# A change to a kernel

A Trainium2 kernel in Tile for eight cores. Each change is traced through the code before it is run; then its result is given, and at the end why.

## The reference

~~~python
import jax, jax.numpy as jnp
from jax import lax
import numpy as np
D_MODEL = 2048
BATCH = 1
SEQ = 256
DEPTH = 1
CHUNK = 64
N_META = 16
ATT_HEADS = 16
ATT_HEAD_DIM = 128
ATT_WIDTH = ATT_HEADS * ATT_HEAD_DIM
CONV_WIDTH = D_MODEL
CONV_GROUPS = 16
CONV_K = 3
Q_BLOCK = 128
EPS = 1e-6
_IN_SIZES = (ATT_WIDTH, ATT_WIDTH, ATT_WIDTH, ATT_HEADS, ATT_WIDTH,
             CONV_WIDTH, CONV_WIDTH, CONV_WIDTH, CONV_WIDTH, D_MODEL, D_MODEL)
N_IN = 4 * ATT_WIDTH + ATT_HEADS + 4 * CONV_WIDTH + 2 * D_MODEL
kernel_name = "fox_shortconv_gated_hybrid_block"
def _split_points():
    pts, acc = [], 0
    for s in _IN_SIZES[:-1]:
        acc += s
        pts.append(acc)
    return pts
def rmsnorm(x, g):
    xf = x.astype(jnp.float32)
    y = xf * lax.rsqrt(jnp.mean(xf * xf, axis=-1, keepdims=True) + EPS)
    return (y * g.astype(jnp.float32)).astype(x.dtype)
def forgetting_attention(q, k, v, log_f):
    b, l, h, dh = q.shape
    nb = l // Q_BLOCK
    c = jnp.cumsum(log_f, axis=1).transpose(0, 2, 1)
    scale = dh ** -0.5
    kpos = jnp.arange(l)
    q_blocks = q.reshape(b, nb, Q_BLOCK, h, dh).transpose(1, 0, 3, 2, 4)
    c_blocks = c.reshape(b, h, nb, Q_BLOCK).transpose(2, 0, 1, 3)
    starts = jnp.arange(nb) * Q_BLOCK
    def one_block(args):
        q_blk, c_blk, start = args
        s = jnp.einsum('bhqd,bkhd->bhqk', q_blk, k).astype(jnp.float32) * scale
        s = s + (c_blk[..., None] - c[:, :, None, :])
        qpos = start + jnp.arange(Q_BLOCK)
        causal = kpos[None, :] <= qpos[:, None]
        p = jax.nn.softmax(jnp.where(causal, s, -jnp.inf), axis=-1)
        return jnp.einsum('bhqk,bkhd->bqhd', p.astype(v.dtype), v)
    out = lax.map(one_block, (q_blocks, c_blocks, starts))
    return out.transpose(1, 0, 2, 3, 4).reshape(b, l, h * dh)
def short_conv(u, w):
    l = u.shape[1]
    up = jnp.pad(u, ((0, 0), (CONV_K - 1, 0), (0, 0)))
    out = up[:, 0:l] * w[0]
    for j in range(1, CONV_K):
        out = out + up[:, j:j + l] * w[j]
    return out
def hybrid_layer(x, norm_g, w_in, b_f, conv_w, w_att_o, w_conv_o, w_out):
    b, l, _ = x.shape
    h = rmsnorm(x, norm_g)
    proj = jnp.einsum('bld,dn->bln', h, w_in)
    (q, k, v, f_logit, z_att, u, gate_b, gate_c, z_conv,
     m_att, m_conv) = jnp.split(proj, _split_points(), axis=-1)
    heads = lambda t: t.reshape(b, l, ATT_HEADS, ATT_HEAD_DIM)
    log_f = jax.nn.log_sigmoid((f_logit + b_f).astype(jnp.float32))
    o_att = forgetting_attention(heads(q), heads(k), heads(v), log_f)
    y_att = jnp.einsum('blc,cd->bld', o_att * jax.nn.silu(z_att), w_att_o)
    o_conv = gate_b * short_conv(gate_c * u, conv_w)
    y_conv = jnp.einsum('blc,cd->bld', o_conv * jax.nn.silu(z_conv), w_conv_o)
    merged = jax.nn.sigmoid(m_att) * y_att + jax.nn.sigmoid(m_conv) * y_conv
    return x + jnp.einsum('bld,de->ble', merged, w_out)
def setup_float32(seed: int = 0) -> dict:
    key = jax.random.key(0)
    ks = jax.random.split(key, 11)
    f32 = jnp.float32
    x = jax.random.normal(ks[0], (BATCH, SEQ, D_MODEL), f32)
    meta_tokens = jax.random.normal(ks[1], (N_META, D_MODEL), f32)
    norm_gain = 1.0 + 0.01 * jax.random.normal(ks[2], (DEPTH, D_MODEL), f32)
    w_in = jax.random.normal(ks[3], (DEPTH, D_MODEL, N_IN), f32) * D_MODEL ** -0.5
    b_f = (jnp.linspace(1.0, 6.0, ATT_HEADS, dtype=f32)[None, :]
           + 0.1 * jax.random.normal(ks[4], (DEPTH, ATT_HEADS), f32))
    conv_w = jax.random.normal(ks[5], (DEPTH, CONV_K, CONV_WIDTH), f32) * CONV_K ** -0.5
    w_att_o = jax.random.normal(ks[6], (DEPTH, ATT_WIDTH, D_MODEL), f32) * ATT_WIDTH ** -0.5
    w_conv_o = jax.random.normal(ks[7], (DEPTH, CONV_WIDTH, D_MODEL), f32) * CONV_WIDTH ** -0.5
    w_out = jax.random.normal(ks[8], (DEPTH, D_MODEL, D_MODEL), f32) * D_MODEL ** -0.5
    final_gain = 1.0 + 0.01 * jax.random.normal(ks[9], (D_MODEL,), f32)
    return {"x": x, "meta_tokens": meta_tokens, "norm_gain": norm_gain, "w_in": w_in,
            "b_f": b_f, "conv_w": conv_w, "w_att_o": w_att_o, "w_conv_o": w_conv_o,
            "w_out": w_out, "final_gain": final_gain}
def reference_float32(x, meta_tokens, norm_gain, w_in, b_f, conv_w, w_att_o, w_conv_o, w_out, final_gain):
    b = x.shape[0]
    l_real = N_META + x.shape[1]
    l_pad = -(-l_real // Q_BLOCK) * Q_BLOCK
    meta = jnp.broadcast_to(meta_tokens.astype(x.dtype)[None], (b, N_META, D_MODEL))
    hdn = jnp.concatenate([meta, x], axis=1)
    hdn = jnp.pad(hdn, ((0, 0), (0, l_pad - l_real), (0, 0)))
    for i in range(DEPTH):
        hdn = hybrid_layer(hdn, norm_gain[i], w_in[i], b_f[i], conv_w[i],
                           w_att_o[i], w_conv_o[i], w_out[i])
    hdn = rmsnorm(hdn, final_gain)
    return hdn[:, N_META:l_real]
_drawn_inputs = setup_float32
def setup_float32(seed=0):
    import zlib
    import numpy as np
    out = dict(_drawn_inputs(seed))
    spreads = {}
    factors = {}
    for name, (base, spread) in spreads.items():
        noise = np.random.default_rng([zlib.crc32(name.encode()), seed]).standard_normal(out[name].shape)
        drawn = base * np.exp(spread * noise) if base else spread * noise
        out[name] = __import__('jax').numpy.asarray(drawn.astype(out[name].dtype))
    for name, factor in factors.items():
        out[name] = (out[name] * factor).astype(out[name].dtype)
    return out
def setup_inputs():
    return {k: jnp.asarray(v).astype(jnp.bfloat16) for k, v in setup_float32(0).items()}
def reference(**inputs):
    out = reference_float32(**{k: v.astype(jnp.float32) for k, v in inputs.items()})
    return jax.tree.map(lambda v: v.astype(jnp.bfloat16), out)
~~~

## The kernel

This version passes the check below.

~~~python
import concourse.bass as bass
from concourse import mybir
from concourse.replica_groups import get_cc_xor_peer_info
from concourse.masks import make_causal_mask, make_identity, make_upper_triangular
AF = mybir.ActivationFunctionType
ALU = mybir.AluOpType
BF = mybir.dt.bfloat16
F32 = mybir.dt.float32
AX = mybir.AxisListType
D = 2048
KB = 16
NM = 16
L = 256
T = NM + L
EPS = 1e-6
OFF = dict(q=0, k=2048, v=4096, f=6144, z=6160, u=8208, gb=10256, gc=12304, zc=14352, ma=16400, mc=18448)
def input_shard_spec():
    r8 = ("core_a", "core_b", "hbm")
    return {
        "b_f": (None, r8),
        "conv_w": (None, None, r8),
        "w_att_o": (None, None, r8),
        "w_conv_o": (None, None, r8),
    }
def kernel(tc, ins, outs):
    nc = tc.nc
    out = outs[0]
    with (
        tc.sbuf_pool(name="const", bufs=1) as cp,
        tc.sbuf_pool(name="wts", bufs=1) as wp,
        tc.sbuf_pool(name="act", bufs=1) as ap_,
        tc.sbuf_pool(name="tmp", bufs=2) as tp,
        tc.tile_pool(name="dram", bufs=1, space=bass.MemoryType.DRAM) as dp,
        tc.psum_pool(name="psp", bufs=4) as psp,
        tc.psum_pool(name="psa", bufs=2) as psa,
        tc.psum_pool(name="pst", bufs=2) as pst,
    ):
        with tc.manual_schedule():
            _body(tc, nc, ins, out, cp, wp, ap_, tp, dp, psp, psa, pst)
def _body(tc, nc, ins, out, cp, wp, ap_, tp, dp, psp, psa, pst):
    ALL = [list(range(8))]
    PIECES = [(0, 128), (128, 64), (192, 64)]
    TOK = [(0, NM), (NM, 128), (NM + 128, 128)]
    x = ins["x"]
    xr = ap_.tile([128, 2, D], BF, name="xr")
    mr = ap_.tile([128, 2, 128], BF, name="mr")
    gc_rows = cp.tile([16, 128], BF, name="gc_rows")
    def load_x(eng, c):
        s = bass.ts(c, 512)
        eng.dma_start(out=xr[:, :, s], in_=x[0, :, s].rearrange("(t p) d -> p t d", p=128))
    load_x(nc.sync, 0)
    for c in range(1, 4):
        load_x(nc.sync, c)
    nc.scalar.dma_start(out=gc_rows[:], in_=ins["norm_gain"][0].rearrange("(a b) -> a b", b=128))
    nc.scalar.preload_act_table_set("natural_log_exp_and_others")
    warm = cp.tile([128, 512], BF, name="warm", tag="sqjB")
    nc.vector.memset(warm[:], 0.0)
    wps = psa.tile([128, 512], F32, name="att")
    for i in range(5):
        nc.tensor.matmul(wps[:], lhsT=warm[:, 0:128], rhs=warm[:], start=True, stop=True)
    ident = cp.tile([128, 128], BF, name="ident")
    make_identity(nc, ident[:])
    bfb = cp.tile([128, 2], BF, name="bfb")
    fgb = cp.tile([128, 128], BF, name="fgb")
    fgw = cp.tile([128, 256], BF, name="fgw")
    cw_rows = cp.tile([6, 128], BF, name="cw_rows")
    vs = [ap_.tile([128, 256], BF, name=f"v{i}") for i in range(3)]
    nc.gpsimd.memset(vs[0][:], 0.0)
    mm = cp.tile([128, 128], BF, name="mm")
    make_causal_mask(nc, mm[:], mask_val=-1e30)
    tri = cp.tile([128, T], BF, name="tri")
    nc.vector.memset(tri[:, 128:T], 1.0)
    for h in range(2):
        nc.gpsimd.dma_start(out=mr[:, h, :], in_=ins["meta_tokens"][:, bass.ts(h, 1024)].rearrange("t (k c) -> k t c", k=8))
    make_upper_triangular(nc, tri[:, 0:128])
    msx = cp.tile([128, 3], F32, name="msx")
    nc.vector.memset(msx[:], 1.0)
    ssx = cp.tile([128, 2], F32, name="ssx")
    mhalf = cp.tile([128, 3], F32, name="mhalf")
    nc.vector.memset(mhalf[:], -0.5)
    epst = cp.tile([128, 1], F32, name="epst")
    nc.vector.memset(epst[:], EPS)
    fl = cp.tile([128, 3, 2], F32, name="fl")
    nc.vector.memset(fl[:], 0.0)
    nlp = cp.tile([128, 3, 128], BF, name="nlp")
    nc.vector.memset(nlp[:], 0.0)
    cb = cp.tile([128, T], BF, name="cb")
    nc.vector.memset(cb[:], 0.0)
    identf = cp.tile([128, 128], F32, name="identf")
    nc.vector.tensor_copy(out=identf[:], in_=ident[:])
    selv = cp.tile([128, 2], F32, name="selv")
    nc.vector.tensor_tensor(out=selv[:], in0=ident[:, 0:2], in1=ident[:, 32:34], op=ALU.add)
    nc.vector.tensor_tensor(out=selv[:], in0=selv[:], in1=ident[:, 64:66], op=ALU.add)
    sel = [cp.tile([128, 128], BF, name=f"sel{h}") for h in range(2)]
    for h in range(2):
        nc.vector.tensor_copy(out=sel[h][:], in_=selv[:, h : h + 1].to_broadcast([128, 128]))
    msel = cp.tile([128, NM], F32, name="msel")
    nc.vector.tensor_reduce(out=msel[:], in_=identf[:].rearrange("p (k t) -> p t k", k=8), op=ALU.add, axis=AX.X)
    onesb = cp.tile([128, 128], BF, name="onesb")
    nc.vector.memset(onesb[:], 1.0)
    pid = nc.sync.partition_id()
    W = {}
    win = ins["w_in"][0].rearrange("(k p) n -> p k n", p=128)
    issued = []
    def wdma(out_, in_):
        d = nc.sync.dma_start(out=out_, in_=in_)
        if len(issued) >= 3:
            tc.add_manual_dep(d.ins, issued[-3].ins.name, mybir.DependencyInfo(mybir.DependencyClass.Sync, mybir.DependencyReason.DATA), reason="weight stream depth")
        issued.append(d)
    def wtile(key, h):
        if key not in W:
            n = 258 if key == "v" else 256
            W[key] = [wp.tile([128, 8, n], BF, name=f"w_{key}{i}") for i in range(2)]
        return W[key][h]
    def load_w(key, h):
        t = wtile(key, h)
        wdma(t[:, :, 0:256], win[:, 8 * h : 8 * h + 8, bass.ds(pid * 256 + OFF[key], 256)])
        if key == "v":
            with nc.allow_non_contiguous_dma(reason="two forget columns"):
                wdma(t[:, :, 256:258], win[:, 8 * h : 8 * h + 8, bass.ds(pid * 2 + OFF["f"], 2)])
    def load_o(key, src):
        v = src[0].rearrange("(k p) n -> p k n", p=128)
        for h in range(2):
            wdma(wtile(key, h)[:], v[:, 8 * h : 8 * h + 8, :])
    for key in ("q", "k"):
        t = wtile(key, 0)
        for e in range(2):
            es = bass.ts(e, 4)
            d = nc.sync.dma_start(out=t[:, es, :], in_=win[:, es, bass.ds(pid * 256 + OFF[key], 256)])
        issued.append(d)
    for key in ("q", "k"):
        load_w(key, 1)
    nc.gpsimd.dma_start(out=bfb[:], in_=ins["b_f"][0:1, :].to_broadcast([128, 2]))
    for key in ("u", "v", "gc", "z", "gb", "zc", "ma", "mc"):
        for h in range(2):
            load_w(key, h)
        if key == "v":
            nc.gpsimd.dma_start(out=cw_rows[:], in_=ins["conv_w"][0].rearrange("j (a b) -> (j a) b", b=128))
    for h in range(2):
        wdma(fgw[:, bass.ts(h, 128)], ins["final_gain"][bass.ds(pid * 128 + 1024 * h, 128)].unsqueeze(0).to_broadcast([128, 128]))
        wdma(fgb[64 * h : 64 * h + 64, :], ins["final_gain"][bass.ds(pid * 128 + 1024 * h, 128)].unsqueeze(0).to_broadcast([64, 128]))
    load_o("ao", ins["w_att_o"])
    load_o("co", ins["w_conv_o"])
    vo = ins["w_out"][0].rearrange("(k p) n -> p k n", p=128)
    def load_wo(h, after=None):
        for g in range(2):
            wdma(wtile("wo", h)[:, :, bass.ts(g, 128)], vo[:, 8 * h : 8 * h + 8, bass.ds(pid * 128 + 1024 * g, 128)])
            if after is not None:
                tc.add_manual_dep(issued[-1].ins, after.ins.name, mybir.DependencyInfo(mybir.DependencyClass.Sync, mybir.DependencyReason.DATA), reason="exchange first")
    load_wo(0)
    xres0 = ap_.tile([128, 2, 128], BF, name="xres0")
    xres = ap_.tile([64, 2, 2, 128], BF, name="xres")
    xv = x[0].rearrange("(i t) (h c) -> t i h c", t=64, h=2)
    for g in range(2):
        nc.sync.dma_start(out=xres0[:, g, :], in_=x[0, 0:128, bass.ds(pid * 128 + 1024 * g, 128)])
        nc.sync.dma_start(out=xres[:, :, g, :], in_=xv[:, 2:4, g, bass.ds(pid * 128, 128)])
    def wk(key, kb):
        return W[key][kb // 8][:, kb % 8, :]
    gps = pst.tile([128, 16], BF, name="tr")
    nc.tensor.transpose(gps[:], gc_rows[:], ident[0:16, 0:16])
    gv = cp.tile([128, 16], F32, name="gv")
    nc.vector.tensor_copy(out=gv[:], in_=gps[:])
    hT = ap_.tile([128, KB, T], BF, name="hT")
    def meta_t():
        ps = pst.tile([128, 2, 128], BF, name="tr")
        for h in range(2):
            nc.tensor.transpose(ps[:, h, :], mr[:, h, :], ident[:])
        nc.vector.tensor_tensor(out=hT[:, :, 0:NM], in0=ps[:].rearrange("p h (k t) -> p (h k) t", k=8), in1=gv[:].unsqueeze(2).to_broadcast([128, KB, NM]), op=ALU.mult)
    def x_t(kp):
        pool, nm_ = (pst, "tr") if kp >= 4 else (psp, "proj")
        ps = pool.tile([128, 2, L], BF, name=nm_)
        for e in range(2):
            c = bass.ts(2 * kp + e, 128)
            nc.tensor.transpose(ps[:, e, 0:128], xr[:, 0, c], ident[:])
            nc.tensor.transpose(ps[:, e, 128:L], xr[:, 1, c], ident[:])
        if kp < 6:
            nc.tensor.matmul(wps[:, 0:128], lhsT=warm[:, 0:128], rhs=warm[:, 0:128], start=True, stop=True)
        if kp % 2 == 0:
            nc.vector.tensor_tensor(out=hT[:, 2 * kp : 2 * kp + 2, NM:T], in0=ps[:], in1=gv[:, 2 * kp : 2 * kp + 2].unsqueeze(2).to_broadcast([128, 2, L]), op=ALU.mult)
        else:
            for e in range(2):
                kb = 2 * kp + e
                if kb == 15:
                    nc.vector.tensor_scalar(out=hT[:, kb, NM:T], in0=ps[:, e, :], scalar1=gv[:, kb : kb + 1], scalar2=None, op0=ALU.mult)
                else:
                    nc.scalar.activation(hT[:, kb, NM:T], ps[:, e, :], AF.Copy, scale=gv[:, kb : kb + 1])
    for kp in range(8):
        x_t(kp)
        if kp == 5:
            meta_t()
    def proj(key, j, lo, n):
        ps = psp.tile([128, n], F32, name="proj")
        for kb in range(KB):
            nc.tensor.matmul(ps[:], lhsT=wk(key, kb)[:, bass.ts(j, 128)], rhs=hT[:, kb, lo : lo + n], start=(kb == 0), stop=(kb == KB - 1))
        return ps
    def f32t(n, nm):
        return tp.tile([128, n], F32, name=nm, tag="f32t", bufs=8)
    qk = [("q", 0, NM, L), ("q", 1, NM, L), ("k", 0, 0, T), ("k", 1, 0, T)]
    qkp = [psp.tile([128, n], F32, name="proj") for (_, _, _, n) in qk]
    bps = psa.tile([128, T], F32, name="att")
    def qk_part(i, lo_, hi_):
        (key, j, lo, n), ps = qk[i], qkp[i]
        for kb in range(lo_, hi_):
            nc.tensor.matmul(ps[:], lhsT=wk(key, kb)[:, bass.ts(j, 128)], rhs=hT[:, kb, lo : lo + n], start=(kb == 0), stop=(kb == KB - 1))
    for i0 in (0, 2):
        for lo_ in (0, 4):
            for i in (i0, i0 + 1):
                qk_part(i, lo_, lo_ + 4)
    qk_part(0, 8, 16)
    junk_t = [cp.tile([128, D], BF, name="sqjA"), cp.tile([128, 256], BF, name="sqjC"), cp.tile([128, D], BF, name="sqjB")]
    ssp = cp.tile([128, 1], F32, name="ssp")
    mrf = mr[:].rearrange("p h c -> p (h c)")
    nc.vector.scalar_tensor_tensor(out=junk_t[1][:], in0=mrf, scalar=1.0, in1=mrf, op0=ALU.mult, op1=ALU.mult, accum_out=ssp[:])
    mps = psa.tile([NM, 1], F32, name="att")
    nc.tensor.matmul(mps[:], lhsT=msel[:], rhs=ssp[:], start=True, stop=True)
    qk_part(1, 8, 16)
    qk_part(2, 8, 16)
    dgh, dgl = {}, {}
    nc.scalar.activation(junk_t[0][:], xr[:, 0, :], AF.Square, accum_out=ssx[:, 0:1])
    nc.vector.scalar_tensor_tensor(out=junk_t[2][:], in0=xr[:, 1, :], scalar=1.0, in1=xr[:, 1, :], op0=ALU.mult, op1=ALU.mult, accum_out=ssx[:, 1:2])
    nc.vector.tensor_scalar(out=msx[0:NM, 0:1], in0=mps[:], scalar1=1.0 / D, scalar2=EPS, op0=ALU.mult, op1=ALU.add)
    nc.vector.tensor_scalar(out=msx[:, 1:3], in0=ssx[:], scalar1=1.0 / D, scalar2=EPS, op0=ALU.mult, op1=ALU.add)
    rsx = cp.tile([128, 3], F32, name="rsx")
    nc.gpsimd.tensor_tensor(out=rsx[:], in0=msx[:], in1=mhalf[:], op=ALU.pow)
    rs = {i: rsx[0 : TOK[i][1], i : i + 1] for i in range(3)}
    for i in (0, 1, 2):
        n = TOK[i][1]
        dgh[i] = cp.tile([n, n], BF, name=f"dgh{i}")
        nc.vector.tensor_scalar(out=dgh[i][:], in0=ident[0:n, 0:n], scalar1=rs[i], scalar2=None, op0=ALU.mult)
    for i in (0, 1, 2):
        n = TOK[i][1]
        dgl[i] = cp.tile([n, n], BF, name=f"dgl{i}")
        nc.vector.scalar_tensor_tensor(out=dgl[i][:], in0=ident[0:n, 0:n], scalar=rs[i], in1=dgh[i][:], op0=ALU.mult, op1=ALU.subtract)
    for b in range(3):
        o_, n_ = TOK[b]
        nc.tensor.matmul(bps[:, o_ : o_ + n_], lhsT=onesb[0:n_, :], rhs=dgh[b][:], start=True, stop=False)
        nc.tensor.matmul(bps[:, o_ : o_ + n_], lhsT=onesb[0:n_, :], rhs=dgl[b][:], start=False, stop=True)
    qk_part(3, 8, 16)
    rsb = cp.tile([128, T], F32, name="rsb")
    nc.vector.tensor_copy(out=rsb[:], in_=bps[:])
    qT = ap_.tile([128, 2, L], BF, name="qT")
    kT = ap_.tile([128, 2, T], BF, name="kT")
    for j in range(2):
        nc.vector.scalar_tensor_tensor(out=qT[:, j, :], in0=qkp[j][:], scalar=128.0 ** -0.5, in1=rsb[:, NM:T], op0=ALU.mult, op1=ALU.mult)
    for j in range(2):
        nc.vector.tensor_tensor(out=kT[:, j, :], in0=qkp[2 + j][:], in1=rsb[:], op=ALU.mult)
    rsb2 = cp.tile([128, T], F32, name="rsb2")
    nc.vector.tensor_tensor(out=rsb2[:], in0=rsb[:], in1=rsb[:], op=ALU.mult)
    t1s = {}
    def conv_u(j):
        pu = proj("u", j, NM - 2, L + 2)
        t1s[j] = f32t(L + 2, "t1")
        nc.vector.tensor_tensor(out=t1s[j][:], in0=pu[:], in1=rsb2[:, NM - 2 : T], op=ALU.mult)
    conv_u(0)
    conv_u(1)
    for i in (0, 1, 2):
        o_, n = TOK[i]
        ps = psp.tile([128, 258], F32, name="proj")
        if i == 0:
            for kk in range(4):
                for g in range(4):
                    kb = 4 * g + kk
                    nc.tensor.matmul(ps[32 * g : 32 * g + NM, :], lhsT=hT[:, kb, 0:NM], rhs=wk("v", kb), start=(kk == 0), stop=(kk == 3))
            src = tp.tile([NM, 258], F32, name="vm", tag="f32t", bufs=8)
            nc.vector.tensor_copy(out=src[:], in_=ps[0:NM, :])
            for g in range(1, 4):
                nxt = tp.tile([NM, 258], F32, name="vm", tag="f32t", bufs=8)
                nc.vector.tensor_tensor(out=nxt[:], in0=ps[32 * g : 32 * g + NM, :], in1=src[:], op=ALU.add)
                src = nxt
        else:
            for kb in range(KB):
                nc.tensor.matmul(ps[:], lhsT=hT[:, kb, o_ : o_ + n], rhs=wk("v", kb), start=(kb == 0), stop=(kb == KB - 1))
            src = ps
        nc.vector.scalar_tensor_tensor(out=fl[0:n, i, :], in0=src[:, 256:258], scalar=rs[i], in1=bfb[0:n, :], op0=ALU.mult, op1=ALU.add)
        nc.scalar.activation(vs[i][0:n, :], src[:, 0:256], AF.Copy, scale=rs[i])
    ab = cp.tile([128, 6], F32, name="ab")
    flf = fl[:].rearrange("p a b -> p (a b)")
    nc.vector.scalar_tensor_tensor(out=ab[:], in0=flf, scalar=-1.0, in1=flf, op0=ALU.mult, op1=ALU.min)
    ex = cp.tile([128, 6], F32, name="ex")
    nc.scalar.activation(ex[:], ab[:], AF.Exp)
    lnv = cp.tile([128, 6], F32, name="lnv")
    nc.scalar.activation(lnv[:], ex[:], AF.Ln, bias=1.0)
    mx = cp.tile([128, 6], F32, name="mx")
    nc.vector.tensor_scalar(out=mx[:], in0=flf, scalar1=-1.0, scalar2=0.0, op0=ALU.mult, op1=ALU.max)
    nl = cp.tile([128, 3, 2], F32, name="nl")
    nc.vector.tensor_tensor(out=nl[:].rearrange("p a b -> p (a b)"), in0=mx[:], in1=lnv[:], op=ALU.add)
    for lo, hi, n in ((0, 1, NM), (1, 3, 128)):
        nc.vector.tensor_copy(out=nlp[0:n, lo:hi, 0:2], in_=nl[0:n, lo:hi, :])
        nc.vector.tensor_tensor(out=nlp[0:n, lo:hi, 32:34], in0=nl[0:n, lo:hi, :], in1=nlp[0:n, lo:hi, 0:2], op=ALU.subtract)
    a_mine = ap_.tile([128, 2, L], BF, name="a_mine")
    c_mine = ap_.tile([128, 2, L], BF, name="c_mine")
    a_all = ap_.tile([128, 8, 2, L], BF, name="a_all", tag="xr")
    c_all = ap_.tile([128, 8, 2, L], BF, name="c_all")
    m_mine = [ap_.tile([128, 2, n], BF, name=f"m_mine{i}") for i, (_, n) in enumerate(PIECES)]
    m_all = [wp.tile([128, 8, 2, n], BF, name=f"m_all{i}", tag=f"w_{('k0', 'k1', 'v0')[i]}") for i, (_, n) in enumerate(PIECES)]
    o_mine = [ap_.tile([128, 258 if i == 0 else 130], BF, name=f"o_mine{i}") for i in range(3)]
    o_all = [ap_.tile([128, 8, 258 if i == 0 else 130], BF, name=f"o_all{i}") for i in range(3)]
    for i in range(3):
        nc.gpsimd.memset(o_all[i][:], 0.0)
    with tc.collective(
        replica_groups=ALL,
        shared_outs=[a_all[:], c_all[:]] + [t[:] for t in m_all] + [t[:] for t in o_all],
        sems=8,
    ) as cc:
        def gather(slot, every, mine, pat):
            inc = cc.remote_dma_broadcast_einops(every, mine, remote_sem=cc.sems[slot], repeat=pat)
            cc.wait_inc(cc.sems[slot], inc, acquire=[every])
        cps = pst.tile([128, 6], BF, name="tr")
        nc.tensor.transpose(cps[:], cw_rows[:], ident[0:6, 0:6])
        cwv = cp.tile([128, 6], F32, name="cwv")
        nc.vector.tensor_copy(out=cwv[:], in_=cps[:])
        acc4 = {}
        cus = {}
        def conv_cu(j, pg):
            cu = f32t(L + 2, "cu")
            nc.vector.tensor_tensor(out=cu[:], in0=pg[:], in1=t1s[j][:], op=ALU.mult)
            cus[j] = cu
        def conv_taps(j):
            cu = cus[j]
            cw = [cwv[:, 2 * i + j : 2 * i + j + 1] for i in range(3)]
            a1 = f32t(L, "a1")
            nc.scalar.activation(a1[:], cu[:, 0:L], AF.Copy, scale=cw[0])
            a2 = f32t(L, "a2")
            nc.vector.scalar_tensor_tensor(out=a2[:], in0=cu[:, 1 : L + 1], scalar=cw[1], in1=a1[:], op0=ALU.mult, op1=ALU.add)
            a3 = f32t(L, "a3")
            nc.vector.scalar_tensor_tensor(out=a3[:], in0=cu[:, 2 : L + 2], scalar=cw[2], in1=a2[:], op0=ALU.mult, op1=ALU.add)
            acc4[j] = f32t(L, "a4")
            nc.gpsimd.tensor_tensor(out=acc4[j][:], in0=a3[:], in1=rsb[:, NM:T], op=ALU.mult)
        bias, sps, pns, sbs, nms, pes, sms = {}, {}, {}, {}, {}, {}, {}
        def att_cum():
            cum = pst.tile([128, T], F32, name="tr")
            for i in range(3):
                o_, n = TOK[i]
                nc.tensor.matmul(cum[:, o_:T], lhsT=nlp[:, i, :], rhs=tri[:, 0 : T - o_], start=(i == 0), stop=(i == 2))
            c0 = tp.tile([2, T], F32, name="c0", tag="f32t", bufs=8)
            nc.vector.tensor_copy(out=c0[:], in_=cum[32:34, :])
            c1 = tp.tile([2, T], F32, name="c1", tag="f32t", bufs=8)
            nc.vector.tensor_tensor(out=c1[:], in0=cum[0:2, :], in1=c0[:], op=ALU.add)
            nc.vector.tensor_copy(out=cb[0:2, :], in_=c1[:])
            c2 = tp.tile([2, T], F32, name="c2", tag="f32t", bufs=8)
            nc.vector.tensor_tensor(out=c2[:], in0=c1[:], in1=cb[0:2, :], op=ALU.subtract)
            nc.vector.tensor_copy(out=cb[32:34, :], in_=c2[:])
            nc.vector.tensor_tensor(out=cb[64:66, :], in0=c2[:], in1=cb[32:34, :], op=ALU.subtract)
        def att_s(h, qt):
            kn = NM + 128 * (qt + 1)
            s = psa.tile([128, T], F32, name="att")
            nc.tensor.matmul(s[:, 0:kn], lhsT=qT[:, h, bass.ts(qt, 128)], rhs=kT[:, h, 0:kn], start=True, stop=False)
            nc.tensor.matmul(s[:, 0:kn], lhsT=sel[h][:], rhs=cb[:, 0:kn], start=False, stop=False)
            nc.tensor.matmul(s[:, kn - 128 : kn], lhsT=ident[:], rhs=mm[:], start=False, stop=True)
            sps[h, qt] = s
        def att_sm1(h, qt):
            kn = NM + 128 * (qt + 1)
            s = sps[h, qt]
            nm = tp.tile([128, 1], F32, name="nm")
            nc.vector.tensor_reduce(out=nm[:], in_=s[:, 0:kn], op=ALU.max, axis=AX.X, negate=True)
            p = tp.tile([128, T], BF, name="p")
            sm = tp.tile([128, 1], F32, name="sm")
            nc.scalar.activation(p[:, 0:kn], s[:, 0:kn], AF.Exp, bias=nm[:], accum_out=sm[:])
            pes[h, qt], sms[h, qt] = p, sm
        def att_sm2(h, qt):
            kn = NM + 128 * (qt + 1)
            ri = tp.tile([128, 1], F32, name="ri")
            nc.vector.reciprocal(out=ri[:], in_=sms[h, qt][:])
            pn = ap_.tile([128, T], BF, name=f"pn{h}{qt}")
            nc.vector.tensor_scalar(out=pn[:, 0:kn], in0=pes[h, qt][:, 0:kn], scalar1=ri[:], scalar2=None, op0=ALU.mult)
            pns[h, qt] = pn
        pTs = {}
        def att_t(h, qt):
            nk = qt + 2
            tps = pst.tile([128, 3, 128], BF, name="tr")
            for i in range(nk):
                o_ = TOK[i][0]
                nc.tensor.transpose(tps[:, i, :], pns[h, qt][:, o_ : o_ + 128], ident[:])
            pT = tp.tile([128, 3, 128], BF, name="pT")
            nc.vector.tensor_copy(out=pT[:, 0:nk, :], in_=tps[:, 0:nk, :])
            pTs[h, qt] = pT
        def att_pv(h, gz):
            ops = psa.tile([128, 256], F32, name="att")
            for qt in range(2):
                for i in range(qt + 2):
                    nc.tensor.matmul(ops[:, bass.ts(qt, 128)], lhsT=vs[i][:, bass.ts(h, 128)], rhs=pTs[h, qt][:, i, :], start=(i == 0), stop=(i == qt + 1))
            nc.vector.tensor_tensor(out=a_mine[:, h, :], in0=ops[:], in1=gz[:], op=ALU.mult)
        def evac_z(ps):
            zs = f32t(L, "zs")
            nc.vector.tensor_tensor(out=zs[:], in0=ps[:], in1=rsb[:, NM:T], op=ALU.mult)
            return zs
        def silu(zs):
            sg = f32t(L, "sg")
            nc.scalar.activation(sg[:], zs[:], AF.Sigmoid)
            gz = f32t(L, "gz")
            nc.vector.tensor_tensor(out=gz[:], in0=zs[:], in1=sg[:], op=ALU.mult)
            return gz
        pg0 = proj("gc", 0, NM - 2, L + 2)
        att_cum()
        conv_cu(0, pg0)
        conv_taps(0)
        pg1 = proj("gc", 1, NM - 2, L + 2)
        conv_cu(1, pg1)
        pz0 = proj("z", 0, NM, L)
        att_s(0, 0)
        att_s(0, 1)
        att_sm1(0, 0)
        att_sm1(0, 1)
        conv_taps(1)
        zs0 = evac_z(pz0)
        att_sm2(0, 0)
        att_sm2(0, 1)
        pz1 = proj("z", 1, NM, L)
        att_s(1, 0)
        att_s(1, 1)
        att_sm1(1, 0)
        att_sm1(1, 1)
        zs1 = evac_z(pz1)
        pb0 = proj("gb", 0, NM, L)
        att_t(0, 0)
        att_t(0, 1)
        att_sm2(1, 0)
        att_sm2(1, 1)
        gz0 = silu(zs0)
        gz1 = silu(zs1)
        pb1 = proj("gb", 1, NM, L)
        att_t(1, 0)
        att_t(1, 1)
        att_pv(0, gz0)
        def conv_out(j, pb):
            o5 = f32t(L, "o5")
            nc.vector.tensor_tensor(out=o5[:], in0=pb[:], in1=acc4[j][:], op=ALU.mult)
            return o5
        o5 = [conv_out(0, pb0), conv_out(1, pb1)]
        cdone = []
        for j in range(2):
            pz = proj("zc", j, NM, L)
            if j == 0:
                att_pv(1, gz1)
                gather(0, a_all[:], a_mine[:], "R p j t -> S p R j t")
            gz = silu(evac_z(pz))
            cdone.append(nc.vector.tensor_tensor(out=c_mine[:, j, :], in0=o5[j][:], in1=gz[:], op=ALU.mult))
        gather(1, c_all[:], c_mine[:], "R p j t -> S p R j t")
        load_wo(1, cdone[1])
        sgm = {}
        sg_all = cp.tile([128, 4, L], F32, name="sg_all", tag="sqjA")
        for key in ("ma", "mc"):
            for j in range(2):
                zs = evac_z(proj(key, j, NM, L))
                sg = sg_all[:, 2 * (key == "mc") + j, :]
                nc.scalar.activation(sg, zs[:], AF.Sigmoid)
                sgm[key, j] = sg
        nc.scalar.preload_act_table_set("sqrt_and_others")
        def branch(key, every, j, o_, n):
            ps = psp.tile([128, n], F32, name="proj")
            for kb in range(KB):
                nc.tensor.matmul(ps[:], lhsT=wk(key, kb)[:, bass.ts(j, 128)], rhs=every[:, kb // 2, kb % 2, o_ : o_ + n], start=(kb == 0), stop=(kb == KB - 1))
            return ps
        def merge(i):
            o_, n = PIECES[i]
            yas = []
            for j in range(2):
                ya = branch("ao", a_all, j, o_, n)
                y1 = tp.tile([128, n], F32, name="y1", tag="y1", bufs=4)
                nc.vector.tensor_tensor(out=y1[:], in0=ya[:], in1=sgm["ma", j][:, o_ : o_ + n], op=ALU.mult)
                yas.append(y1)
            for j in range(2):
                yc = branch("co", c_all, j, o_, n)
                y2 = tp.tile([128, n], F32, name="y2", tag="y2")
                nc.vector.tensor_tensor(out=y2[:], in0=yc[:], in1=sgm["mc", j][:, o_ : o_ + n], op=ALU.mult)
                nc.vector.tensor_tensor(out=m_mine[i][:, j, :], in0=yas[j][:], in1=y2[:], op=ALU.add)
            gather(2 + i, m_all[i][:], m_mine[i][:], "R p j t -> S p R j t")
        def outp_mm(i):
            w = 256 if i == 0 else 128
            ps = psp.tile([128, w], F32, name="proj")
            if i == 0:
                nc.tensor.matmul(ps[:], lhsT=ident[:], rhs=xres0[:].rearrange("p h c -> p (h c)"), start=True, stop=False)
                for kb in range(KB):
                    nc.tensor.matmul(ps[:], lhsT=m_all[0][:, kb // 2, kb % 2, :], rhs=wk("wo", kb), start=False, stop=(kb == KB - 1))
            else:
                for g in range(2):
                    nc.tensor.matmul(ps[64 * g : 64 * g + 64, :], lhsT=ident[0:64, 0:64], rhs=xres[:, i - 1, g, :], start=True, stop=False)
                for kb in range(KB):
                    for g in range(2):
                        nc.tensor.matmul(ps[64 * g : 64 * g + 64, :], lhsT=m_all[i][:, kb // 2, kb % 2, :], rhs=wk("wo", kb)[:, bass.ts(g, 128)], start=False, stop=(kb == KB - 1))
            return ps
        def outp_evac(i, ps):
            w = 256 if i == 0 else 128
            junk = tp.tile([128, w], F32, name="rj", tag="rj")
            sso = tp.tile([128, 1], F32, name="sso")
            nc.scalar.activation(junk[:], ps[:], AF.Square, accum_out=sso[:])
            nc.vector.tensor_tensor(out=o_mine[i][:, 0:w], in0=ps[:], in1=(fgw if i == 0 else fgb)[:], op=ALU.mult)
            nc.vector.tensor_copy(out=o_mine[i][:, w : w + 1], in_=sso[:])
            nc.vector.tensor_tensor(out=o_mine[i][:, w + 1 : w + 2], in0=sso[:], in1=o_mine[i][:, w : w + 1], op=ALU.subtract)
        def outp(i):
            outp_evac(i, outp_mm(i))
        def keep_own(i):
            nc.scalar.activation(o_all[i][:, 0, :], o_mine[i][:], AF.Copy)
        def send_out(which):
            for arm in tc.SwitchCoreId([mybir.EngineType.Pool]):
                rank = arm.logical % 8
                base = arm.logical - rank
                total = 0
                for r in range(1, 8):
                    total += bin(get_cc_xor_peer_info(base + r, r, node_id_4=arm.node_id_4).peer_dma_mask).count("1")
                for i in which:
                    if rank:
                        to = get_cc_xor_peer_info(arm.logical, rank, node_id_4=arm.node_id_4)
                        cc.remote_dma(o_all[i][:, rank, :], o_mine[i][:], remote_sem=cc.sems[5 + i], pid=to.peer_pid, routing_id=to.peer_routing_id, dma_engine_mask=to.peer_dma_mask)
                    else:
                        cc.wait_inc(cc.sems[5 + i], total, acquire=[o_all[i][:]])
        sqs = {}
        def norm_a(i):
            st = tp.tile([128, 1], F32, name="st")
            if i == 0:
                nc.vector.tensor_reduce(out=st[:], in_=o_all[0][:, :, 256:258], op=ALU.add, axis=AX.XY)
            else:
                sj = tp.tile([128, 8, 2], F32, name="sj")
                for g in range(2):
                    hs = slice(64 * g, 64 * g + 64)
                    nc.vector.scalar_tensor_tensor(out=sj[hs, :, :], in0=o_all[i][0:64, :, 128:130], scalar=1.0, in1=o_all[i][64:128, :, 128:130], op0=ALU.mult, op1=ALU.add, accum_out=st[hs, :])
            sqs[i] = tp.tile([128, 1], F32, name="fsq")
            nc.scalar.activation(sqs[i][:], st[:], AF.Sqrt, scale=1.0 / D, bias=epst[:])
        fos, rfs = {}, {}
        def norm_r(i):
            rfs[i] = tp.tile([128, 1], F32, name="rf")
            nc.vector.reciprocal(out=rfs[i][:], in_=sqs[i][:])
        def norm_0(g):
            if not fos:
                fos[0] = ap_.tile([128, 2, 8, 128], BF, name="fo0", tag="xr")
            o_, i_ = fos[0][:, g, :, :], o_all[0][:, :, bass.ts(g, 128)]
            if g == 0:
                nc.scalar.activation(o_, i_, AF.Copy, scale=rfs[0][:])
            else:
                nc.vector.tensor_scalar(out=o_, in0=i_, scalar1=rfs[0][:], scalar2=None, op0=ALU.mult)
            nc.sync.dma_start(out=out[0, 0:128, bass.ts(g, 1024)], in_=o_.rearrange("p r c -> p (r c)"))
        def norm_b(i):
            o_, n = PIECES[i]
            norm_r(i)
            fo = wp.tile([128, 8, 128], BF, name=f"fo{i}", tag=f"w_{('q0', 'q1', 'u0')[i]}")
            nc.vector.tensor_scalar(out=fo[:], in0=o_all[i][:, :, 0:128], scalar1=rfs[i][:], scalar2=None, op0=ALU.mult)
            nc.sync.dma_start(out=out[0, o_ : o_ + n, :].rearrange("t (h c) -> h t c", h=2), in_=fo[:].rearrange("p r c -> p (r c)"))
        merge(0)
        merge(1)
        merge(2)
        outp(0)
        outp(1)
        keep_own(0)
        ps2 = outp_mm(2)
        send_out((0, 1))
        norm_a(0)
        norm_r(0)
        outp_evac(2, ps2)
        send_out((2,))
        keep_own(1)
        norm_0(1)
        norm_0(0)
        norm_a(1)
        keep_own(2)
        norm_b(1)
        norm_a(2)
        norm_b(2)
~~~

## The check

Each version is built for the chip and then run in the instruction-level simulator with its race detector on. The run must end, and the outputs must be finite and agree with the reference within bounds. A version can fail by a data race, a semaphore race, a deadlock, NaN or inf, wrong values, a read of memory that it has not written, or a refusal by the build. The simulator fills memory that was never written with NaN and refuses most reads of bytes that still belong to an earlier tile. Tile gives a tile its slot at its first write; tiles of one tag take their slots in the order in which the code first writes them, while other ready work may be reordered; a deadlock over slots is found when the kernel is built. The race detector takes semaphore waits and drains, with what follows from them, as order. Queue order serves between TensorE's matmuls and transposes, except in the row-tile case below; on another engine it does not order a compute instruction's write after an earlier compute instruction's read, whatever the distance. It also counts as data races, when nothing orders them, two engines on one PSUM bank and 32-partition quadrant, reads included; two matmuls from different row tiles of one tiling mode into one bank and quadrant; and two Pool instructions in which different Q7 cores both read or both write the same 16 partitions, the cores being counted from each operand's start partition. A wait on an engine's compute instruction covers its earlier compute instructions. Most reads of SBUF or PSUM bytes last written under another tensor's name are refused, padding included.

## Change 1, to the kernel above

~~~diff
--- before.py
+++ after.py
@@ -70,16 +70,12 @@
     make_causal_mask(nc, mm[:], mask_val=-1e30)
     tri = cp.tile([128, T], BF, name="tri")
     nc.vector.memset(tri[:, 128:T], 1.0)
-    for h in range(2):
-        nc.gpsimd.dma_start(out=mr[:, h, :], in_=ins["meta_tokens"][:, bass.ts(h, 1024)].rearrange("t (k c) -> k t c", k=8))
     make_upper_triangular(nc, tri[:, 0:128])
     msx = cp.tile([128, 3], F32, name="msx")
     nc.vector.memset(msx[:], 1.0)
     ssx = cp.tile([128, 2], F32, name="ssx")
     mhalf = cp.tile([128, 3], F32, name="mhalf")
     nc.vector.memset(mhalf[:], -0.5)
-    epst = cp.tile([128, 1], F32, name="epst")
-    nc.vector.memset(epst[:], EPS)
     fl = cp.tile([128, 3, 2], F32, name="fl")
     nc.vector.memset(fl[:], 0.0)
     nlp = cp.tile([128, 3, 128], BF, name="nlp")
@@ -128,6 +124,9 @@
             es = bass.ts(e, 4)
             d = nc.sync.dma_start(out=t[:, es, :], in_=win[:, es, bass.ds(pid * 256 + OFF[key], 256)])
         issued.append(d)
+        if key == "q":
+            for h in range(2):
+                nc.sync.dma_start(out=mr[:, h, :], in_=ins["meta_tokens"][:, bass.ts(h, 1024)].rearrange("t (k c) -> k t c", k=8))
     for key in ("q", "k"):
         load_w(key, 1)
     nc.gpsimd.dma_start(out=bfb[:], in_=ins["b_f"][0:1, :].to_broadcast([128, 2]))
@@ -162,12 +161,12 @@
     nc.vector.tensor_copy(out=gv[:], in_=gps[:])
     hT = ap_.tile([128, KB, T], BF, name="hT")
     def meta_t():
-        ps = pst.tile([128, 2, 128], BF, name="tr")
+        ps = psa.tile([128, 2, 128], BF, name="att")
         for h in range(2):
             nc.tensor.transpose(ps[:, h, :], mr[:, h, :], ident[:])
         nc.vector.tensor_tensor(out=hT[:, :, 0:NM], in0=ps[:].rearrange("p h (k t) -> p (h k) t", k=8), in1=gv[:].unsqueeze(2).to_broadcast([128, KB, NM]), op=ALU.mult)
     def x_t(kp):
-        pool, nm_ = (pst, "tr") if kp >= 4 else (psp, "proj")
+        pool, nm_ = (pst, "tr") if kp in (4, 5) else (psp, "proj")
         ps = pool.tile([128, 2, L], BF, name=nm_)
         for e in range(2):
             c = bass.ts(2 * kp + e, 128)
@@ -186,8 +185,6 @@
                     nc.scalar.activation(hT[:, kb, NM:T], ps[:, e, :], AF.Copy, scale=gv[:, kb : kb + 1])
     for kp in range(8):
         x_t(kp)
-        if kp == 5:
-            meta_t()
     def proj(key, j, lo, n):
         ps = psp.tile([128, n], F32, name="proj")
         for kb in range(KB):
@@ -197,7 +194,6 @@
         return tp.tile([128, n], F32, name=nm, tag="f32t", bufs=8)
     qk = [("q", 0, NM, L), ("q", 1, NM, L), ("k", 0, 0, T), ("k", 1, 0, T)]
     qkp = [psp.tile([128, n], F32, name="proj") for (_, _, _, n) in qk]
-    bps = psa.tile([128, T], F32, name="att")
     def qk_part(i, lo_, hi_):
         (key, j, lo, n), ps = qk[i], qkp[i]
         for kb in range(lo_, hi_):
@@ -206,6 +202,8 @@
         for lo_ in (0, 4):
             for i in (i0, i0 + 1):
                 qk_part(i, lo_, lo_ + 4)
+                if i == 0 and lo_ == 4:
+                    meta_t()
     qk_part(0, 8, 16)
     junk_t = [cp.tile([128, D], BF, name="sqjA"), cp.tile([128, 256], BF, name="sqjC"), cp.tile([128, D], BF, name="sqjB")]
     ssp = cp.tile([128, 1], F32, name="ssp")
@@ -214,6 +212,7 @@
     mps = psa.tile([NM, 1], F32, name="att")
     nc.tensor.matmul(mps[:], lhsT=msel[:], rhs=ssp[:], start=True, stop=True)
     qk_part(1, 8, 16)
+    bps = psa.tile([128, T], F32, name="att")
     qk_part(2, 8, 16)
     dgh, dgl = {}, {}
     nc.scalar.activation(junk_t[0][:], xr[:, 0, :], AF.Square, accum_out=ssx[:, 0:1])
@@ -445,7 +444,6 @@
                 sg = sg_all[:, 2 * (key == "mc") + j, :]
                 nc.scalar.activation(sg, zs[:], AF.Sigmoid)
                 sgm[key, j] = sg
-        nc.scalar.preload_act_table_set("sqrt_and_others")
         def branch(key, every, j, o_, n):
             ps = psp.tile([128, n], F32, name="proj")
             for kb in range(KB):
@@ -482,15 +480,13 @@
         def outp_evac(i, ps):
             w = 256 if i == 0 else 128
             junk = tp.tile([128, w], F32, name="rj", tag="rj")
-            sso = tp.tile([128, 1], F32, name="sso")
-            nc.scalar.activation(junk[:], ps[:], AF.Square, accum_out=sso[:])
+            nc.scalar.activation(junk[:], ps[:], AF.Square, scale=D ** -0.5, accum_out=o_mine[i][:, w : w + 2].bitcast(F32))
             nc.vector.tensor_tensor(out=o_mine[i][:, 0:w], in0=ps[:], in1=(fgw if i == 0 else fgb)[:], op=ALU.mult)
-            nc.vector.tensor_copy(out=o_mine[i][:, w : w + 1], in_=sso[:])
-            nc.vector.tensor_tensor(out=o_mine[i][:, w + 1 : w + 2], in0=sso[:], in1=o_mine[i][:, w : w + 1], op=ALU.subtract)
         def outp(i):
             outp_evac(i, outp_mm(i))
+        U16 = mybir.dt.uint16
         def keep_own(i):
-            nc.scalar.activation(o_all[i][:, 0, :], o_mine[i][:], AF.Copy)
+            nc.scalar.activation(o_all[i][:, 0, :].bitcast(U16), o_mine[i][:].bitcast(U16), AF.Copy)
         def send_out(which):
             for arm in tc.SwitchCoreId([mybir.EngineType.Pool]):
                 rank = arm.logical % 8
@@ -504,22 +500,19 @@
                         cc.remote_dma(o_all[i][:, rank, :], o_mine[i][:], remote_sem=cc.sems[5 + i], pid=to.peer_pid, routing_id=to.peer_routing_id, dma_engine_mask=to.peer_dma_mask)
                     else:
                         cc.wait_inc(cc.sems[5 + i], total, acquire=[o_all[i][:]])
-        sqs = {}
-        def norm_a(i):
+        fos, rfs = {}, {}
+        def norm_r(i):
             st = tp.tile([128, 1], F32, name="st")
             if i == 0:
-                nc.vector.tensor_reduce(out=st[:], in_=o_all[0][:, :, 256:258], op=ALU.add, axis=AX.XY)
+                nc.vector.tensor_reduce(out=st[:], in_=o_all[0][:, :, 256:258].bitcast(F32), op=ALU.add, axis=AX.XY)
             else:
-                sj = tp.tile([128, 8, 2], F32, name="sj")
+                sj = tp.tile([128, 8, 1], F32, name="sj")
+                ss = o_all[i][:, :, 128:130].bitcast(F32)
                 for g in range(2):
                     hs = slice(64 * g, 64 * g + 64)
-                    nc.vector.scalar_tensor_tensor(out=sj[hs, :, :], in0=o_all[i][0:64, :, 128:130], scalar=1.0, in1=o_all[i][64:128, :, 128:130], op0=ALU.mult, op1=ALU.add, accum_out=st[hs, :])
-            sqs[i] = tp.tile([128, 1], F32, name="fsq")
-            nc.scalar.activation(sqs[i][:], st[:], AF.Sqrt, scale=1.0 / D, bias=epst[:])
-        fos, rfs = {}, {}
-        def norm_r(i):
+                    nc.vector.scalar_tensor_tensor(out=sj[hs, :, :], in0=ss[0:64], scalar=1.0, in1=ss[64:128], op0=ALU.mult, op1=ALU.add, accum_out=st[hs, :])
             rfs[i] = tp.tile([128, 1], F32, name="rf")
-            nc.vector.reciprocal(out=rfs[i][:], in_=sqs[i][:])
+            nc.vector.tensor_scalar(out=rfs[i][:], in0=st[:], scalar1=EPS, scalar2=-0.5, op0=ALU.add, op1=ALU.pow)
         def norm_0(g):
             if not fos:
                 fos[0] = ap_.tile([128, 2, 8, 128], BF, name="fo0", tag="xr")
@@ -529,29 +522,27 @@
             else:
                 nc.vector.tensor_scalar(out=o_, in0=i_, scalar1=rfs[0][:], scalar2=None, op0=ALU.mult)
             nc.sync.dma_start(out=out[0, 0:128, bass.ts(g, 1024)], in_=o_.rearrange("p r c -> p (r c)"))
-        def norm_b(i):
+        def norm_b(i, parts):
             o_, n = PIECES[i]
             norm_r(i)
-            fo = wp.tile([128, 8, 128], BF, name=f"fo{i}", tag=f"w_{('q0', 'q1', 'u0')[i]}")
-            nc.vector.tensor_scalar(out=fo[:], in0=o_all[i][:, :, 0:128], scalar1=rfs[i][:], scalar2=None, op0=ALU.mult)
-            nc.sync.dma_start(out=out[0, o_ : o_ + n, :].rearrange("t (h c) -> h t c", h=2), in_=fo[:].rearrange("p r c -> p (r c)"))
+            fo = ap_.tile([128, 8, 128], BF, name=f"fo{i}")
+            for c in range(parts):
+                cs = bass.ts(c, 8 // parts)
+                nc.vector.tensor_scalar(out=fo[:, cs, :], in0=o_all[i][:, cs, 0:128], scalar1=rfs[i][:], scalar2=None, op0=ALU.mult)
+                dst = out[0, o_ : o_ + n, :].rearrange("t (h c) -> h t c", h=2)[:, :, bass.ts(c, 1024 // parts)]
+                (nc.scalar if c else nc.sync).dma_start(out=dst, in_=fo[:, cs, :].rearrange("p r c -> p (r c)"))
         merge(0)
         merge(1)
         merge(2)
         outp(0)
         outp(1)
         keep_own(0)
-        ps2 = outp_mm(2)
-        send_out((0, 1))
-        norm_a(0)
+        outp(2)
+        keep_own(1)
+        keep_own(2)
+        send_out((0, 1, 2))
         norm_r(0)
-        outp_evac(2, ps2)
-        send_out((2,))
-        keep_own(1)
         norm_0(1)
         norm_0(0)
-        norm_a(1)
-        keep_own(2)
-        norm_b(1)
-        norm_a(2)
-        norm_b(2)
+        norm_b(1, 1)
+        norm_b(2, 2)
~~~

### Trace

1. The diff, hunk by hunk.
 - The two `mr` loads leave the Pool queue, and `epst` goes.
 - The `mr` loads return on `nc.sync` after the first `q` loads.
 - `meta_t` uses psa tag "att" instead of pst "tr"; `x_t` for kp 6 and 7 uses psp "proj".
 - `meta_t()` moves into the q/k loop, after `qk_part(0, 4, 8)`; `bps = psa.tile(...)` moves down.
 - The sqrt table preload goes.
 - `outp_evac` writes its fp32 sum into `o_mine[i][:, w:w+2].bitcast(F32)` with `scale=D ** -0.5`; `sso` goes.
 - `keep_own` copies as uint16.
 - `norm_a` merges into `norm_r`, with a VectorE `pow`; `sqs` goes.
 - `norm_b` gets `fo1`, `fo2` in `ap_`, and `parts` slices over two queues.
 - The tail has one `send_out((0, 1, 2))`, with all three `keep_own` before it.

2. `mr` load. `nc.sync.dma_start(out=mr[:, h, :], ...)` for h = 0, 1 writes all 128 partitions × 256 columns. The source view is [8, 16, 128], 2048 elements per k, and the destination is [128, 128]: equal counts, no cast, no transpose, so HWDGE is allowed. The Trainium skill's DMA page restricts casts and accumulates to GpSimd, and neither occurs here. The first readers are the transposes in `meta_t` and the `ssp` reduction, both written later. Does the manual chain change? The new DMAs are not appended to `issued`; the list still holds one entry for q and one for k, so `issued[-3]` is unchanged.

3. psa, two slots. First writes in code order: `wps` (slot 0, warm matmuls), `meta_t`'s ps (slot 1), `mps`, `bps`, then `att_s`. `mps` needs a slot when it is written; `wps` had its last access at kp = 5, so slot 0 is free. `bps` comes next and is written after the `dgh`/`dgl` work. It needs slot 1, freed by the VectorE write of `hT[:, :, 0:NM]`, which precedes it. The `mps` reader, `msx[0:NM, 0:1]`, also stands before `bps`. The first `att_s` then waits for `mps`, already read, and the second for `bps`, read into `rsb` earlier. No cycle.

4. psp, four slots. kp 0..3 take slots 0..3; kp 6 takes kp 0's slot and kp 7 takes kp 1's, after their evacuations into `hT`. `qkp[0]`, `qkp[1]` take kp 2's and kp 3's slots, `qkp[2]` kp 6's and `qkp[3]` kp 7's. First writes follow that order: i = 0, 1, then 2, 3. A [128, 2, 256] bf16 tile is 1024 bytes, within one bank. Could kp 7's ScalarE read of kb 14 meet VectorE's read of kb 15 in one bank? Tile serializes two engines on a bank within a tensor. pst holds gps, kp 4, kp 5; the third waits for gps's copy into `gv`. This closes.

5. `hT` meta columns. `qk_part(0)` and `qk_part(1)` read from NM = 16 up and do not need them. `qk_part(2, 0, 4)` reads columns 0..271 and follows `meta_t`, which runs at i0 = 0, lo_ = 4, i = 0. The transposes sit between matmuls of open groups, but in another bank, so their bit clearing cannot reach `qkp`.

6. Removed names. `epst` had one reader, the Sqrt; both are gone, as are `sso` and `sqs`. No Sqrt remains in the kernel, so the preload has no consumer.

7. The fp32 sum. For i = 0, w = 256: byte 512 in a 516-byte row. For i = 1, 2: byte 256 in a 260-byte row. All are multiples of 4, so the alignment rule of the Trainium skill's SBUF page holds. The result is the sum of (ps·D^-0.5)², the sum of squares divided by 2048. VectorE writes columns 0..w-1 of the same tile, disjoint bytes. Both engines read `ps`; the bank pair is serialized.

8. `keep_own` on uint16. Does ScalarE keep the bits? It computes in fp32, and every integer up to 65535 is exact there; `AF.Copy` without scale returns it. Copying as bf16 could meet a low half with a NaN pattern, and the bitcast avoids that. The ScalarE page lists no integer restriction, which is not proof; this remains a small doubt. `cc.remote_dma(o_all[i][:, rank, :], o_mine[i][:], ...)` still carries the bytes as bf16. About one low half in 256 looks like a bf16 NaN or inf, but a same-dtype DMA moves bytes and no arithmetic reads them as bf16: `norm_0` and `norm_b` read only columns 0..255 and 0..127. A finiteness test on the DMA itself would be the one way to trip.

9. `norm_r`. For i = 0, `o_all[0][:, :, 256:258].bitcast(F32)` is [128, 8, 1] with row steps 258/2 = 129: whole. The reduction over XY gives the mean square over 8 × 256 = 2048 columns. For i = 1 the two halves `ss[0:64]`, `ss[64:128]` are each [64, 8, 1]; their sum, accumulated over 8, covers both column groups. Both halves g write `st[hs]`. The inputs start in different quadrants; Tile orders later VectorE work behind that. Then (st + EPS)^-0.5 in one `tensor_scalar`, add then `pow`; operands are fp32 SBUF and immediates. The Trainium skill does not say whether VectorE takes `pow`; the builder's ALU list has it, and GpSimd already uses it. On cores other than 0, slots 1..7 hold the memset zeros and slot 0 is their own, so st is positive and finite.

10. The sends. Core r ≠ 0 sends o_mine[0], [1], [2] into core 0's slot r; core 0 waits on sems 5, 6, 7, each for `total`, acquiring `o_all[i]`. Does `keep_own(1)` or `(2)` race with arriving data? It writes slot 0 only, while arrivals land in slots 1..7. The acquire then stands after it, the arrangement piece 0 had before. Can core 0 wait for a sender that waits for core 0? Senders need `outp(2)`, which needs the `m_all[2]` gather; core 0 issues its part in `merge(2)`, before `send_out`. No cycle.

11. `norm_b(2, 2)`. c = 0 covers slots 0..3 and columns 0..511 on sync; c = 1 covers slots 4..7 and 512..1023 on scalar. Source [128, 512], destination [2, 64, 512]: equal counts, disjoint ranges. `rf` and `st` have two slots; the third tile reuses piece 0's after `norm_0` has read it.

12. Space. `fo1` and `fo2` add 2 × 2048 bytes. Approximate sums: const 17.5 KB, weights 106.6 KB, act 49.5 KB, tmp 16.8 KB, about 190,400 bytes against about 212,992. It fits.

13. Weighing. No certain fault was found. The riskiest new access is the fp32 sum carried through the bf16 tile and the bf16-typed remote DMA; it is closed by `.bitcast(F32)` at the reader and `.bitcast(U16)` in `keep_own`. Residual doubts are NaN patterns seen by a DMA check and the legality of `pow` on VectorE. The forecast is a pass.

Verdict before the run: it passes the check (chance of passing: 82 in 100).

### Result

The version produced NaN or inf.

~~~text
concourse.bass_interp.WorkerFailure: Worker process crashed during simulation: 2 (exit code 1), 4 (exit code 1), 5 (exit code 1), 6 (exit code 1), 7 (exit code 1)
Worker 2 raised bass_rust.NonfiniteError: o_mine1_561 has 1 nan elements, 0.006009615384615385%
(The other workers' errors are in this exception's `raised`, and on stderr.)
~~~

## Trying a fix

Step 8 found this fault: one NaN in `o_mine1_561` is one of 128 × 130 = 16640 bf16 elements. A repair can type the bytes that `cc.remote_dma` carries so that the sum stays one fp32 number; `keep_own` already avoids the bf16 reading.

~~~diff
--- before.py
+++ after.py
@@ -498,5 +498,5 @@
                     if rank:
                         to = get_cc_xor_peer_info(arm.logical, rank, node_id_4=arm.node_id_4)
-                        cc.remote_dma(o_all[i][:, rank, :], o_mine[i][:], remote_sem=cc.sems[5 + i], pid=to.peer_pid, routing_id=to.peer_routing_id, dma_engine_mask=to.peer_dma_mask)
+                        cc.remote_dma(o_all[i][:, rank, :].bitcast(F32), o_mine[i][:].bitcast(F32), remote_sem=cc.sems[5 + i], pid=to.peer_pid, routing_id=to.peer_routing_id, dma_engine_mask=to.peer_dma_mask)
                     else:
                         cc.wait_inc(cc.sems[5 + i], total, acquire=[o_all[i][:]])
~~~

Rows of 258 and 130 bf16 elements become 129 and 65 fp32 words, at offsets that are multiples of 4 bytes. Each payload word has a finite bf16 in its high half, so it is finite, and the sum is read as itself; a real NaN there would still be found. The risks are `remote_dma` refusing a bitcast view of a shared output, and a hidden fault in VectorE's `pow`. A pass is the likelier outcome. Chance of passing: 82 in 100.

The patched version stopped with an error in the simulator.

~~~text
concourse.bass_interp.WorkerFailure: Worker process crashed during simulation: 2 (exit code 1), 3 (exit code 1), 4 (exit code 1), 6 (exit code 1), 7 (exit code 1), 8 (exit code 1)
Worker 2 raised NotImplementedError: DVE TensorScalarPtr wait:S[DVE_88]>=122 out=[dt.float32@rf_2829_set:[[1, 128], [1, 1]]] in=[dt.float32@st_2827_set:[[1, 128], [1, 1]], 0.000001, -0.5] op0=AluOpType.add reverse0=False op1=AluOpType.pow reverse1=False apply_transpose=False is_tensor_scalar_addr=False is_scalar_tensor_tensor=False is_tensor_tensor_scan=False negate_second_output=False  update:S[DVE_88]++1 layer=timed_kernel: pow has no VectorE implementation on trn2 (neuron-cc rejects it); use GpSimd
(The other workers' errors are in this exception's `raised`, and on stderr.)
~~~

### A second try, on top of the first

Worker 2's NaN in `o_mine1` does not recur, so the first fault is likely gone there and another now shows; the other workers' errors are not printed. The new message refuses the VectorE instruction that reads `st_2827`, adds 0.000001 and applies `pow` with -0.5 into `rf_2829`: trn2 has no VectorE `pow`. That is change 1's last line of `norm_r`, which replaced the ScalarE Sqrt and the reciprocal, and step 9 trusted it. A repair that keeps the Sqrt and its table out must take the power elsewhere. The kernel already does this for `rsx`: VectorE adds EPS, then `nc.gpsimd.tensor_tensor` raises to `mhalf`. The same pair serves all three calls of `norm_r`. No other VectorE line uses `pow`.

~~~diff
--- before.py
+++ after.py
@@ -513,5 +513,7 @@
                     nc.vector.scalar_tensor_tensor(out=sj[hs, :, :], in0=ss[0:64], scalar=1.0, in1=ss[64:128], op0=ALU.mult, op1=ALU.add, accum_out=st[hs, :])
             rfs[i] = tp.tile([128, 1], F32, name="rf")
-            nc.vector.tensor_scalar(out=rfs[i][:], in0=st[:], scalar1=EPS, scalar2=-0.5, op0=ALU.add, op1=ALU.pow)
+            se = tp.tile([128, 1], F32, name="se")
+            nc.vector.tensor_scalar(out=se[:], in0=st[:], scalar1=EPS, scalar2=None, op0=ALU.add)
+            nc.gpsimd.tensor_tensor(out=rfs[i][:], in0=se[:], in1=mhalf[:, 0:1], op=ALU.pow)
         def norm_0(g):
             if not fos:
~~~

The Pool form of `pow` is the one that `rsx` uses, on SBUF fp32 operands that all start at partition 0. `mhalf` keeps its own slot to the end, and `se` adds only two small slots. The Pool work stands after the sends, and Tile orders it with VectorE and ScalarE. The remaining risk is a fault past the first `norm_r` call, such as the sliced stores or the mixed-quadrant sums. Chance of passing: 86 in 100.

The patched version passed the check.

The pass confirms both causes: the one `remote_dma` line removed the NaN, and the Pool `pow` replaced an operation that VectorE lacks. The fp32 view moves the same bytes, so it only quiets the check; the `pow` patch cures its fault. It keeps one VectorE step, the add, and puts one Pool step after it for each piece. The patched version was not run on a chip.

## Why change 1 failed

The deciding rule is the checker's: values that `cc.remote_dma` reads as a float type must be finite in that type. Before the change the two tail columns held a bf16 value and its bf16 remainder, both numbers. Afterwards they held one fp32 number, whose low half need not be finite as bf16.

The second fault rests on the simulator's refusal: VectorE has no `pow` on trn2. Before the change ScalarE's Sqrt and VectorE's reciprocal gave the same factor.

To the first fault only the checker objects: the copy moves the bits as U16, a same-dtype DMA moves bytes, and the sums are read as fp32.

The trace in hindsight. Step 8 held the first fault and closed it wrongly. It gave the rate, "About one low half in 256", and named a finiteness test on the DMA as "the one way to trip", but never multiplied. Each sending core has 128 such halves in each of three tiles; over seven senders that is 2688 draws, or some 10 hits. Step 13 therefore ranked a near certainty as a residual doubt. The view at the access decides: `o_mine[i][:]` in `cc.remote_dma` was read as bf16, and viewing it as F32 there was enough while the tile stayed BF.

Step 9 held the second fault. It argued from the builder's ALU list and from GpSimd's use of `pow`, and neither shows that VectorE has it. The kernel's own `rsx` lines split the work, with the add on VectorE and the power on GpSimd, which was the printed form to copy.

To carry over. When a change stores fp32 bits inside a bf16 tile through a bitcast, look at the type under which each later access reads them, a DMA's included, and count the halves it will see as bf16, at about 1 in 256 each; give such an access a type in which the bits are finite, such as the wider float type or, for a copy of bits, an integer type of the same width as in `keep_own`. An operation that one engine runs is no evidence that another engine has it.
